# A change to a kernel

A Trainium2 kernel in Tile for eight cores. Each change is traced through the code before it is run; then its result is given, and at the end why.

## The inputs

From the reference program:

~~~python
D_MODEL = 1024
BATCH = 1
SEQ = 1024
DEPTH = 2
N_MIXERS = 2
N_A_LAYERS = (DEPTH + 1) // 2
N_B_LAYERS = DEPTH // 2
A_HEADS = 16
A_HEAD_DIM = 64
A_WIDTH = A_HEADS * A_HEAD_DIM
DILATION_PAIRS = ((128, 1), (512, 4), (2048, 16))
N_DIL = len(DILATION_PAIRS)
A_QBLOCK = 128
A_IN_COLS = N_DIL * 3 * A_WIDTH + A_WIDTH
SSM_INNER = 2 * D_MODEL
SSM_HEAD_DIM = 64
SSM_HEADS = SSM_INNER // SSM_HEAD_DIM
SSM_STATE = 128
SSM_GROUPS = 4
SSM_CONV = 5
SSM_CHUNK = 128
SSM_CONV_DIM = SSM_INNER + 2 * SSM_GROUPS * SSM_STATE
SSM_IN_COLS = SSM_INNER + SSM_CONV_DIM + 2 * SSM_HEADS
DEEPNORM_ALPHA = (2 * DEPTH) ** 0.25
DEEPNORM_BETA = (8 * DEPTH) ** -0.25
LN_EPS = 1e-5
RMS_EPS = 1e-5
kernel_name = "hybrid_dilated_attn_ssd_encoder"
_drawn_inputs = setup_float32
def setup_float32(seed: int = 0) -> dict:
    key = jax.random.key(0)
    ks = jax.random.split(key, 20)
    f32 = jnp.float32
    nrm = lambda k, shape, scale: jax.random.normal(k, shape, f32) * scale
    x = jax.random.normal(ks[0], (BATCH, SEQ, D_MODEL), f32)
    c = jax.random.normal(ks[1], (BATCH, D_MODEL), f32)
    ada_w = nrm(ks[2], (DEPTH, D_MODEL, 3 * D_MODEL), D_MODEL ** -0.5)
    ada_b = nrm(ks[3], (DEPTH, 3 * D_MODEL), 0.02)
    ln_g = 1.0 + nrm(ks[4], (DEPTH, D_MODEL), 0.02)
    ln_b = nrm(ks[5], (DEPTH, D_MODEL), 0.02)
    a_w_in = nrm(ks[6], (N_A_LAYERS, D_MODEL, A_IN_COLS), D_MODEL ** -0.5)
    a_w_out = nrm(ks[7], (N_A_LAYERS, A_WIDTH, D_MODEL), DEEPNORM_BETA * A_WIDTH ** -0.5)
    b_w_in = nrm(ks[8], (N_B_LAYERS, D_MODEL, SSM_IN_COLS), D_MODEL ** -0.5)
    b_conv_w = nrm(ks[9], (N_B_LAYERS, SSM_CONV, SSM_CONV_DIM), SSM_CONV ** -0.5)
    b_conv_b = nrm(ks[10], (N_B_LAYERS, SSM_CONV_DIM), 0.02)
    dt0 = jnp.exp(jax.random.uniform(ks[11], (N_B_LAYERS, 2, SSM_HEADS), f32,
                                     math.log(1e-3), math.log(1e-1)))
    b_dt_bias = dt0 + jnp.log(-jnp.expm1(-dt0))
    b_a_log = jnp.log(jax.random.uniform(ks[12], (N_B_LAYERS, 2, SSM_HEADS), f32, 1.0, 16.0))
    b_d = 1.0 + nrm(ks[13], (N_B_LAYERS, SSM_HEADS), 0.02)
    b_norm_w = 1.0 + nrm(ks[14], (N_B_LAYERS, SSM_INNER), 0.02)
    b_w_out = nrm(ks[15], (N_B_LAYERS, SSM_INNER, D_MODEL), DEEPNORM_BETA * SSM_INNER ** -0.5)
    return {"x": x, "c": c, "ada_w": ada_w, "ada_b": ada_b, "ln_g": ln_g, "ln_b": ln_b,
            "a_w_in": a_w_in, "a_w_out": a_w_out,
            "b_w_in": b_w_in, "b_conv_w": b_conv_w, "b_conv_b": b_conv_b,
            "b_dt_bias": b_dt_bias, "b_a_log": b_a_log, "b_d": b_d,
            "b_norm_w": b_norm_w, "b_w_out": b_w_out}
def setup_float32(seed=0):
    import zlib
    import numpy as np
    out = dict(_drawn_inputs(seed))
    spreads = {}
    factors = {'ada_b': 4.64, 'b_conv_b': 8.0, 'b_d': 8.0, 'b_norm_w': 8.0}
    for name, (base, spread) in spreads.items():
        noise = np.random.default_rng([zlib.crc32(name.encode()), seed]).standard_normal(out[name].shape)
        drawn = base * np.exp(spread * noise) if base else spread * noise
        out[name] = __import__('jax').numpy.asarray(drawn.astype(out[name].dtype))
    for name, factor in factors.items():
        out[name] = (out[name] * factor).astype(out[name].dtype)
    return out
def setup_inputs():
    return {k: jnp.asarray(v).astype(jnp.bfloat16) for k, v in setup_float32(0).items()}
~~~

## The kernel

This version passes the check below. Parts that the changes do not touch are left out, as marked.

~~~python
import numpy as np
import ml_dtypes
import concourse.bass as bass
from concourse import mybir
from concourse.replica_groups import get_cc_xor_peer_info
AF = mybir.ActivationFunctionType
ALU = mybir.AluOpType
AX = mybir.AxisListType
BF = mybir.dt.bfloat16
F32 = mybir.dt.float32
ALL = ("core_a", "core_b", "hbm")
GROUPS = [list(range(8))]
ALPHA = 4.0 ** 0.25
NEG = -1.0e30
def input_shard_spec():
    return {
        "ada_w": (None, None, ALL),
        "ada_b": (None, ALL),
        "b_norm_w": (None, ALL),
        "b_d": (None, ALL),
        "b_dt_bias": (None, None, ALL),
        "b_a_log": (None, None, ALL),
    }
# ... lines 24 to 44 left out
class _InOrder:
    def __init__(self, tc, eng):
        self.tc, self.eng = tc, eng
    def __getattr__(self, name):
        fn = getattr(self.eng, name)
        def call(*a, **k):
            r = fn(*a, **k)
            self.tc.keep_in_program_order(r)
            return r
        return call
def kernel(tc, ins, outs):
    nc = tc.nc
    VP, SP_, PP = _InOrder(tc, nc.vector), _InOrder(tc, nc.scalar), _InOrder(tc, nc.tensor)
# ... lines 58 to 63 left out
    V, S, PE, GP = nc.vector, nc.scalar, nc.tensor, nc.gpsimd
    with tc.sbuf_pool(name="persist", bufs=1) as pp, tc.tile_pool(name="dram", bufs=1, space=bass.MemoryType.DRAM) as dram:
# ... lines 66 to 69 left out
        masks = pp.tile([128, 5, 128], BF, name="masks")
        ident = masks[:, 0, :]
        m_le, m_ge, m_gt, m_lt = (masks[:, i, :] for i in (1, 2, 3, 4))
        prow = pp.tile([16, 128], BF, name="prow")
        prow2 = pp.tile([18, 128], BF, name="prow2")
        woa = pp.tile([128, 8, 1024], BF, name="woa")
        wob = pp.tile([128, 16, 1024], BF, name="wob")
        wz = pp.tile([128, 8, 264], BF, name="wz")
        wx = pp.tile([128, 8, 512], BF, name="wx")
        xown = pp.tile([128, 1024], BF, name="xown")
        g0b = pp.tile([128, 1024], BF, name="g0b")
        b0b = pp.tile([128, 1024], BF, name="b0b")
        par = pp.tile([128, 32], F32, name="par")
        modc = pp.tile([128, 2, 24], F32, name="modc")
        sm8 = pp.tile([128, 24], F32, name="sm8")
        diag = pp.tile([128, 20, 128], BF, name="diag")
        cvp = pp.tile([128, 24], F32, name="cvp")
        DI = pp.tile([128, 4, 128], BF, name="DI")
        G1 = pp.tile([128, 8], F32, name="G1")
        B1 = pp.tile([128, 8], F32, name="B1")
        ones = pp.tile([128, 128], BF, name="ones")
        crow = pp.tile([24, 128], BF, name="crow")
        smb = pp.tile([128, 20], BF, name="smb")
        nrm = pp.tile([128, 1024], BF, name="nrm")
        grow = pp.tile([128, 2, 1024], BF, name="grow")
        h1T = [pp.tile([128, 2, 128], BF, name=f"h1T{i}") for i in range(4)]
        def rsqrt(dst, src, pool, nm):
            mh = pool.tile([128, 1], F32, name=nm)
            V.memset(mh[:], -0.5)
            GP.tensor_tensor(out=dst, in0=src, in1=mh[:], op=ALU.pow)
        with tc.sbuf_pool(name="phA", bufs=1) as pa, tc.psum_pool(name="psg", bufs=4) as psg:
            hT = pa.tile([128, 8, 1024], BF, name="hT")
            qh = [pa.tile([128, 3, 1024], BF, name=f"q{h}") for h in range(2)]
            kh = [pa.tile([128, 3, 1024], BF, name=f"k{h}") for h in range(2)]
            wA = pa.tile([128, 8, 10, 128], BF, name="wA")
            adaw1 = pa.tile([128, 8, 384], BF, name="adaw1")
            biasT = pa.tile([128, 2, 640], BF, name="biasT")
            slp = pa.tile([128, 6], F32, name="slp")
            early_cm = tc.sbuf_pool(name="early", bufs=1)
            pe_ = early_cm.__enter__()
            adaw0 = pe_.tile([128, 8, 384], BF, name="adaw0")
            xs = pe_.tile([128, 8, 1024], BF, name="xs")
            dists = pe_.tile([128, 384], BF, name="dists")
            def ld(out, in_):
                tc.keep_in_program_order(nc.sync.dma_start(out=out, in_=in_))
# ... lines 115 to 120 left out
            warm = pa.tile([128, 1], F32, name="warm")
# ... lines 122 to 127 left out
            epsc = pa.tile([128, 1], F32, name="epsc")
            V.memset(epsc[:], 1e-5)
            aI = pa.tile([128, 2, 128], BF, name="aI")
# ... lines 131 to 135 left out
            pt = ps1.tile([128, 64], BF, name="ip")
            PE.transpose(pt[:, 0:14], prow[0:14, :], masks[0:14, 0, 0:14])
            V.tensor_copy(out=par[:, 0:14], in_=pt[:, 0:14])
            cth = pa.tile([128, 8], F32, name="cth")
            S.activation(out=cth[:], in_=par[:, 0:8], func=AF.Tanh, scale=0.5)
            cnd2 = pa.tile([128, 8], F32, name="cnd2")
            V.scalar_tensor_tensor(out=cnd2[:], in0=cth[:], scalar=1.0, in1=par[:, 0:8], op0=ALU.add, op1=ALU.mult)
            cnd = pa.tile([128, 8], BF, name="cnd")
            V.tensor_scalar(out=cnd[:], in0=cnd2[:], scalar1=0.5, scalar2=None, op0=ALU.mult)
            def mod(l, adw, after=None):
                mps = ps1.tile([128, 4], F32, name="ip")
# ... lines 147 to 150 left out
                mloc = pa.tile([128, 3], F32, name=f"mloc{l}")
                V.tensor_tensor(out=mloc[:], in0=mps[:, 0:3], in1=par[:, 8 + 3 * l:11 + 3 * l], op=ALU.add)
                mall = pa.tile([128, 8, 3], F32, name=f"mall{l}")
                with tc.collective(replica_groups=GROUPS, shared_outs=[mall[:]], sems=1) as cc:
                    inc = cc.remote_dma_broadcast_einops(mall[:], mloc[:], remote_sem=cc.sems[0], repeat="R p f -> S p R f")
                    if after is not None:
                        with tc.issue_after(cc.last_trigger.ins):
                            after(mloc)
                    cc.wait_inc(cc.sems[0], inc, acquire=[mall[:]])
                (V if l else VP).tensor_copy(out=modc[:, l, :], in_=mall[:].rearrange("p a b -> p (a b)"))
                (V if l else VP).tensor_scalar(out=modc[:, l, 8:16], in0=modc[:, l, 8:16], scalar1=1.0, scalar2=None, op0=ALU.add)
                return mall
            def hold(mloc):
                GP.tensor_copy(out=wA[:, 0, :, 0:1], in_=mloc[:, 0:1].unsqueeze(1).broadcast_to((128, 10, 1)))
                for g in (1, 2):
                    for h in range(2):
                        GP.memset(qh[h][64 - 64 * h:128 - 64 * h, g, :], 0.0)
                        GP.memset(kh[h][64 - 64 * h:128 - 64 * h, g, :], 0.0)
                for h in range(2):
                    GP.memset(kh[h][64 - 64 * h:65 - 64 * h, :, :], 1.0)
            def hold1(mloc):
                GP.tensor_copy(out=woa[:, 0, 0:1], in_=mloc[:, 0:1])
                GP.tensor_copy(out=wob[:, :, 0:1], in_=mloc[:, 0:1].unsqueeze(1).broadcast_to((128, 16, 1)))
# ... lines 174 to 176 left out
            def load_w(b):
                ld(wA[:, :, b, :], wAv[:, :, bass.ds(pid * 128 + b * 1024, 128)])
# ... lines 179 to 200 left out
            for k in range(8):
                tps[k] = (psg if k % 2 == 0 else ps1).tile([128, 8, 128], BF, name="g" if k % 2 == 0 else "ip")
                for t in range(8):
                    PE.transpose(tps[k][:, t, :], xs[:, t, k * 128:(k + 1) * 128], ident)
            def hT_half(k, hf):
                cs = slice(hf * 512, (hf + 1) * 512)
                src = tps[k][:].rearrange("p a b -> p (a b)")[:, cs]
                if k in (0, 1, 3, 4, 6):
                    VP.tensor_scalar(out=hT[:, k, cs], in0=src, scalar1=modc[:, 0, 8 + k:9 + k], scalar2=modc[:, 0, k:k + 1], op0=ALU.mult, op1=ALU.add)
                else:
                    SP_.activation(out=hT[:, k, cs], in_=src, func=AF.Identity, scale=modc[:, 0, 8 + k:9 + k], bias=modc[:, 0, k:k + 1])
# ... lines 212 to 223 left out
            vw = pl.tile([128, 3, 8, 256], BF, name="vw")
            mrow = pl.tile([65, 3, 1024], BF, name="mrow")
            GP.memset(vw[:, :, :, 64:192], 2.0)
            GP.memset(mrow[:], 0.0)
            def proj_half(b, hf):
                ip = ps1.tile([128, 512], F32, name="ip")
                for n, k in enumerate((1, 2, 0, 5, 3, 7, 4, 6)):
                    PE.matmul(ip[:], lhsT=wA[:, k, b, :], rhs=hT[:, k, hf * 512:(hf + 1) * 512], start=(n == 0), stop=(n == 7))
                return ip
            BANKS1 = [[[0, 7], [1, 2], [3, 4], [5, 6]], [[0, 1], [2, 3], [4, 5], [6, 7]], [[0, 1, 2, 3], [4, 5, 6, 7]]]
            BANKS2 = [[[4, 5], [0, 1], [2, 3], [6, 7]], BANKS1[1], BANKS1[2]]
            def tile_rows(ap, g, t):
                if g == 0:
                    return ap[:, t * 128:(t + 1) * 128]
                if g == 1:
                    r, b = divmod(t, 2)
                    return ap.rearrange("p (i r) -> p r i", r=4)[:, r, b * 128:(b + 1) * 128]
                return ap.rearrange("p (i r) -> p r i", r=8)[:, t, :]
            def win(g, t):
                if g == 0:
                    lo, hi = max(0, 128 * t - 64), min(1024, 128 * t + 192)
                    return lo, hi, lo - (128 * t - 64)
                if g == 1:
                    b = t % 2
                    lo, hi = (0, 192) if b == 0 else (64, 256)
                    return lo, hi, lo - (128 * b - 64)
                return 0, 128, 0
            def win_cols(ap, g, t):
                lo, hi, _ = win(g, t)
                if g == 0:
                    return ap[:, lo:hi]
                if g == 1:
                    return ap.rearrange("p (i r) -> p r i", r=4)[:, t // 2, lo:hi]
                return ap.rearrange("p (i r) -> p r i", r=8)[:, t, :]
            def score(g, tl, h, stat, mov, bias=True):
                bk = psg.tile([128, 512], F32, name="g")
                rng, o = [], 0
                for t in tl:
                    lo, hi, off = win(g, t)
                    rng.append((o, o + hi - lo, (0, 256, 512)[g] + off))
                    o += hi - lo
                if not bias:
                    pass
                elif len({(b - a, f) for a, b, f in rng}) == 1:
                    W, f = rng[0][1], rng[0][2]
                    PE.matmul(bk[:, 0:o].rearrange("p (a b) -> p a b", a=len(tl)), lhsT=ident,
                              rhs=biasT[:, h, f:f + W].unsqueeze(1).broadcast_to((128, len(tl), W)),
                              start=True, stop=False, skip_group_check=True)
                else:
                    for a, b, f in rng:
                        PE.matmul(bk[:, a:b], lhsT=ident, rhs=biasT[:, h, f:f + b - a], start=(a == 0), stop=False, skip_group_check=True)
                for (a, b, _), t in zip(rng, tl):
                    PE.matmul(bk[:, a:b], lhsT=tile_rows(stat, g, t), rhs=win_cols(mov, g, t), start=(not bias and a == 0), stop=(t == tl[-1]), skip_group_check=True)
                return bk, rng, o
            mt = pl.tile([128, 2, 3, 8], F32, name="mt")
            mtb = pl.tile([128, 48], BF, name="mtb")
            def max_bank(g, tl):
                for h in range(2):
                    bk, rng, o = score(g, tl, h, qh[h][:, g, :], kh[h][:, g, :], False)
                    for (a, b, f), t in zip(rng, tl):
                        junk = pl.tile([128, 256], BF, name="junk", bufs=2)
                        V.tensor_tensor_reduce(out=junk[:, 0:b - a], in0=bk[:, a:b], in1=biasT[:, h, f:f + b - a], scale=1.0, scalar=-3.0e38,
                                               op0=ALU.add, op1=ALU.max, accum_out=mt[:, h, g, t:t + 1])
            def qk_half(g, qi, hf):
                ip = proj_half(3 * g + qi, hf)
                cs = slice(hf * 512, (hf + 1) * 512)
                if qi == 0:
                    S.activation(out=qh[0][0:64, g, cs], in_=ip[0:64, :], func=AF.Copy, scale=0.125)
                    S.activation(out=qh[1][64:128, g, cs], in_=ip[64:128, :], func=AF.Copy, scale=0.125)
                else:
                    S.activation(out=kh[0][0:64, g, cs], in_=ip[0:64, :], func=AF.Copy)
                    V.tensor_copy(out=kh[1][64:128, g, cs], in_=ip[64:128, :])
            def v_quad(g, t0):
                ip = ps1.tile([128, 512], F32, name="ip")
                for ti in range(4):
                    for k in range(8):
                        PE.matmul(ip[:, ti * 128:(ti + 1) * 128], lhsT=tile_rows(hT[:, k, :], g, t0 + ti), rhs=wA[:, k, 3 * g + 2, :],
                                  start=(k == 0), stop=(k == 7))
                src = ip[:].rearrange("p (t h d) -> p t h d", t=4, h=2)
                S.activation(out=vw[:, g, t0:t0 + 4, 0:64], in_=src[:, :, 0, :], func=AF.Copy)
                S.activation(out=vw[:, g, t0:t0 + 4, 192:256], in_=src[:, :, 1, :], func=AF.Copy)
            gcol = pl.tile([128, 2, 8], BF, name="gcol")
            g16 = pl.tile([16, 128], BF, name="g16")
            gdr = dram.tile([16, 128], BF, name="gdr")
# ... lines 308 to 311 left out
            for g in range(2):
                for i_ in range(4):
                    qk_half(g + 1, *halves[i_])
                    max_bank(g, BANKS1[g][i_])
                    if g == 0 and i_ == 1:
                        mall1 = mod(1, adaw1, hold1)
                        ld(woa[:], ins["a_w_out"][0].rearrange("(k p) e -> p k e", p=128))
# ... lines 319 to 321 left out
                    if g == 1 and i_ == 2:
                        GP.tensor_copy(out=gcol[:, 0, :], in_=modc[:, 0, 16:24])
                        GP.tensor_copy(out=gcol[:, 1, :], in_=mall1[:].rearrange("p a b -> p (a b)")[:, 16:24])
                        gt = psg.tile([16, 128], BF, name="g")
                        PE.transpose(gt[:], gcol[:].rearrange("p l k -> p (l k)"), ident)
# ... lines 327 to 329 left out
            tg = pl.tile([128, 1024], BF, name="tg")
            sg = pl.tile([128, 1024], BF, name="sg")
            for hf in range(2):
                ip = proj_half(9, hf)
                cs = slice(hf * 512, (hf + 1) * 512)
                S.activation(out=tg[:, cs], in_=ip[:], func=AF.Tanh, scale=0.5)
                if hf == 1:
                    tc.keep_in_program_order(S.preload_act_table_set("natural_log_exp_and_others"))
                V.scalar_tensor_tensor(out=sg[:, cs], in0=tg[:, cs], scalar=1.0, in1=ip[:], op0=ALU.add, op1=ALU.mult)
            max_bank(2, BANKS1[2][0])
            max_bank(2, BANKS1[2][1])
            v_quad(0, 0)
            v_quad(0, 4)
            mTp = psg.tile([48, 128], BF, name="g")
            VP.tensor_copy(out=mtb[:], in_=mt[:].rearrange("p h g t -> p (h g t)"))
            PE.transpose(mTp[:], mtb[:], ident)
            mTn = pl.tile([48, 128], BF, name="mTn")
# ... lines 347 to 350 left out
            nmt = pl.tile([65, 1024], BF, name="nmt")
            nm = pl.tile([65, 1024], BF, name="nm")
# ... lines 353 to 356 left out
            for h in range(2):
                r = 64 - 64 * h
                ld(out=qh[h][r:r + 1, :, :], in_=nm[r:r + 1, :].unsqueeze(1).broadcast_to((1, 3, 1024)))
            ld(wz[:, :, 256:260], bwv[:, :, bass.ds(pid * 4 + 5120, 4)])
            ld(wz[:, :, 260:264], bwv[:, :, bass.ds(pid * 4 + 5152, 4)])
            ld(wz[:, :, 0:256], bwv[:, :, bass.ds(pid * 256, 256)])
            ld(wx[:, :, 0:256], bwv[:, :, bass.ds(pid * 256 + 2048, 256)])
            ld(wx[:, :, 256:384], bwv[:, :, bass.ds(grp * 128 + 4096, 128)])
            ld(wx[:, :, 384:512], bwv[:, :, bass.ds(grp * 128 + 4608, 128)])
            for t, nm_ in ((g0b, "ln_g"), (b0b, "ln_b")):
                ld(t[:], ins[nm_][0:1, :].broadcast_to((128, 1024)))
            pt = psg.tile([128, 64], BF, name="g")
            PE.transpose(pt[:, 0:18], prow2[0:18, :], masks[0:18, 0, 0:18])
            VP.tensor_copy(out=par[:, 14:32], in_=pt[:, 0:18])
            cp = psg.tile([128, 64], BF, name="g")
# ... lines 372 to 378 left out
            VP.tensor_tensor(out=B1[:], in0=par[:, 22:30], in1=modc[:, 1, 8:16], op=ALU.mult)
            VP.tensor_tensor(out=B1[:], in0=B1[:], in1=modc[:, 1, 0:8], op=ALU.add)
            for k in range(8):
                (VP if k < 5 else GP).tensor_tensor(out=woa[:, k, :], in0=woa[:, k, :], in1=grow[:, 0, :], op=ALU.mult)
            for k in range(6):
                (GP if k < 6 else VP).tensor_tensor(out=wob[:, k, :], in0=wob[:, k, :], in1=grow[:, 1, :], op=ALU.mult)
            for g in (1, 2):
                for t0 in (0, 4):
# ... lines 387 to 390 left out
            ACC = [[ps2.tile([128, 512], F32, name=f"acc{h}{i}") for i in range(2)] for h in range(2)]
            started = set()
            def pv(g, t, h, P):
# ... lines 394 to 400 left out
                elif g == 1:
                    r = t // 2
                    for bnk in range(2):
                        a, b2 = max(lo, bnk * 128), min(hi, bnk * 128 + 128)
                        if a < b2:
                            segs.append((bnk, lambda T, a=a, b2=b2, bnk=bnk: T.rearrange("p (i r) -> p r i", r=4)[:, r, a - bnk * 128:b2 - bnk * 128], P[:, a - lo:b2 - lo]))
                else:
                    for bnk in range(2):
                        segs.append((bnk, lambda T: T.rearrange("p (i r) -> p r i", r=8)[:, t, :], P[:, bnk * 64:(bnk + 1) * 64]))
                for bnk, of, rhs in segs:
                    PE.matmul(of(ACC[h][bnk][:]), lhsT=vw[:, g, t, 128 * h:128 * h + 128], rhs=rhs,
                              start=((bnk, h) not in started), stop=False, skip_group_check=True)
                    started.add((bnk, h))
            for g in (2, 1, 0):
                for tl in BANKS2[g]:
                    for h in range(2):
                        by_dve = h == 1 and tl != [6, 7]
                        bk, rng, o = score(g, tl, h, kh[h][:, g, :], qh[h][:, g, :], not by_dve)
                        p_ = pl.tile([128, 512], BF, name="p", bufs=6)
                        if by_dve:
                            sc = pl.tile([128, 512], F32, name="sc", bufs=3)
                            if len({(b - a, f) for a, b, f in rng}) == 1:
                                W, f = rng[0][1], rng[0][2]
                                V.tensor_tensor(out=sc[:, 0:o].rearrange("p (a b) -> p a b", b=W), in0=bk[:, 0:o].rearrange("p (a b) -> p a b", b=W),
                                                in1=biasT[:, h, f:f + W].unsqueeze(1).broadcast_to((128, len(tl), W)), op=ALU.add)
                            else:
                                for a, b, f in rng:
                                    V.tensor_tensor(out=sc[:, a:b], in0=bk[:, a:b], in1=biasT[:, h, f:f + b - a], op=ALU.add)
                        S.activation(out=p_[:, 0:o], in_=(sc if by_dve else bk)[:, 0:o], func=AF.Exp)
                        for (a, b, _), t in zip(rng, tl):
                            pv(g, t, h, p_[:, a:b])
            yT = pl.tile([128, 1024], BF, name="yT")
            yw = pl.tile([128, 1024], BF, name="ywt")
            rz = pl.tile([128, 1024], BF, name="rz")
            lnz = pl.tile([128, 1024], F32, name="lnz")
            for hf in range(2):
                cs = slice(hf * 512, (hf + 1) * 512)
                S.activation(out=lnz[0:64, cs], in_=ACC[0][hf][64:128, :], func=AF.Ln)
                S.activation(out=lnz[64:128, cs], in_=ACC[1][hf][0:64, :], func=AF.Ln)
                S.activation(out=rz[:, cs], in_=lnz[:, cs], func=AF.Exp, scale=-1.0)
                VP.tensor_tensor(out=yw[0:64, cs], in0=ACC[0][hf][0:64, :], in1=sg[0:64, cs], op=ALU.mult)
                VP.tensor_tensor(out=yw[64:128, cs], in0=ACC[1][hf][64:128, :], in1=sg[64:128, cs], op=ALU.mult)
                VP.tensor_tensor(out=yT[:, cs], in0=yw[:, cs], in1=rz[:, cs], op=ALU.mult)
            for k in range(9, 16):
                VP.tensor_tensor(out=wob[:, k, :], in0=wob[:, k, :], in1=grow[:, 1, :], op=ALU.mult)
            def busy(n, bank):
                for _ in range(n):
                    PP.matmul(bank[:], lhsT=ident, rhs=woa[:, 0, 0:256], start=True, stop=True, skip_group_check=True)
            yR = pl.tile([128, 8, 128], BF, name="yR")
            with tc.collective(replica_groups=GROUPS, shared_outs=[yR[:]], sems=1) as cc:
                inc = cc.remote_dma_broadcast_einops(yR[:], yT[:].rearrange("p (s f) -> p s f", s=8), remote_sem=cc.sems[0],
                                                     rearrange="R p S f -> S p R f")
                cc.wait_inc(cc.sems[0], inc, acquire=[yR[:]])
            ops = [psg.tile([128, 256], F32, name="g") for _ in range(4)]
            ps2_cm.__exit__(None, None, None)
# ... lines 456 to 462 left out
            st = pl.tile([128, 4, 6], F32, name="st")
# ... lines 464 to 467 left out
            spare = ps3.tile([128, 256], F32, name="t")
            busy(17, spare)
            mv = pl.tile([128, 2], F32, name="mv")
            VP.bn_aggr(out=mv[:], in_=st[:])
            lv = pl.tile([128, 1], F32, name="lv")
            S.activation(out=lv[:], in_=mv[:, 1:2], func=AF.Ln, bias=epsc[:])
            rstd = pl.tile([128, 1], F32, name="rstd")
            S.activation(out=rstd[:], in_=lv[:], func=AF.Exp, scale=-0.5)
            nmr = pl.tile([128, 1], F32, name="nmr")
            VP.scalar_tensor_tensor(out=nmr[:], in0=mv[:, 0:1], scalar=-1.0, in1=rstd[:], op0=ALU.mult, op1=ALU.mult)
            for qd in range(4):
                src = ops[qd][:]
                dst = nrm[:, qd * 256:(qd + 1) * 256]
                if qd % 2 == 0:
                    VP.tensor_scalar(out=dst, in0=src, scalar1=rstd[:], scalar2=nmr[:], op0=ALU.mult, op1=ALU.add)
                else:
                    S.activation(out=dst, in_=src, func=AF.Identity, scale=rstd[:], bias=nmr[:])
            for q in range(4):
                tp = ps3.tile([128, 2, 128], BF, name="t")
# ... lines 487 to 489 left out
                for i in range(2):
                    k = q * 2 + i
                    if q % 2 == 0:
                        VP.tensor_scalar(out=h1T[q][:, i, :], in0=tp[:, i, :], scalar1=G1[:, k:k + 1], scalar2=B1[:, k:k + 1], op0=ALU.mult, op1=ALU.add)
                    else:
                        S.activation(out=h1T[q][:, i, :], in_=tp[:, i, :], func=AF.Identity, scale=G1[:, k:k + 1], bias=B1[:, k:k + 1])
            spare = psg.tile([128, 256], F32, name="g")
# ... lines 497 to 499 left out
        with tc.sbuf_pool(name="phB", bufs=1, reuse_waits="tile") as pb, tc.psum_pool(name="pq", bufs=2) as pq:
            Hb = pb.tile([128, 4, 8, 2, 128], BF, name="H")
            H = [Hb[:, i] for i in range(4)]
            with tc.collective(replica_groups=GROUPS, shared_outs=[Hb[:]], sems=4) as cc:
                incs = [cc.remote_dma_broadcast_einops(H[i].rearrange("p r k s -> p r (k s)"), h1T[i][:].rearrange("p k s -> p (k s)"),
                                                       remote_sem=cc.sems[i], repeat="R p f -> S p R f") for i in range(4)]
                for i in range(4):
                    cc.wait_inc(cc.sems[i], incs[i], acquire=[H[i]])
            def busy2(n):
                bank = pq.tile([128, 512], F32, name="ip", bufs=3)
                for _ in range(n):
                    PP.matmul(bank[:], lhsT=ident, rhs=nrm[:, 0:512], start=True, stop=True, skip_group_check=True)
            busy2(11)
            ax1 = pb.tile([128, 1024], F32, name="ax1")
            g1b = pb.tile([128, 1024], BF, name="g1b")
            b1b = pb.tile([128, 1024], BF, name="b1b")
            ld(out=g1b[:], in_=ins["ln_g"][1:2, :].broadcast_to((128, 1024)))
            ld(out=b1b[:], in_=ins["ln_b"][1:2, :].broadcast_to((128, 1024)))
            for i in range(20):
                VP.tensor_scalar(out=diag[:, i, :], in0=ident, scalar1=cvp[:, i:i + 1], scalar2=None, op0=ALU.mult)
            for h in range(4):
                VP.tensor_scalar(out=DI[:, h, :], in0=ident, scalar1=sm8[:, 16 + h:17 + h], scalar2=None, op0=ALU.mult)
            xpad = pb.tile([128, 4, 1028], BF, name="xpad")
            V.memset(xpad[:, :, 0:2], 0.0)
            V.memset(xpad[:, :, 1026:1028], 0.0)
            dtp = pq.tile([128, 8, 8], F32, name="lp", bufs=3)
            first = [pq.tile([128, 512], F32, name="ip", bufs=3) for n in range(3)]
            def xbc(ip, j, hf, ks):
                for k in ks:
                    PE.matmul(ip[:], lhsT=wx[:, k, j * 128:(j + 1) * 128], rhs=H[k // 2][:, hf * 4:hf * 4 + 4, k % 2, :], start=(k == 0), stop=(k == 7))
            for q in range(4):
                ks = (2 * q, 2 * q + 1)
                for c in range(8):
                    for k in ks:
                        PE.matmul(dtp[:, c, :], lhsT=H[q][:, c, k % 2, :], rhs=wz[:, k, 256:264], start=(c == 0 and k == 0), stop=(c == 7 and k == 7), skip_group_check=True)
                for n, j in enumerate((2, 3, 0)):
                    xbc(first[n], j, 0, ks)
            dt = pb.tile([128, 8, 8], F32, name="dt")
            dta = pb.tile([128, 2, 64], F32, name="dta")
            acb = pb.tile([128, 8, 8], BF, name="acb")
            dtv = dt[:].rearrange("p a b -> p (a b)")
            VP.tensor_tensor(out=dt[:], in0=dtp[:], in1=sm8[:, 0:8].unsqueeze(1).broadcast_to((128, 8, 8)), op=ALU.add)
            S.activation(out=dta[:, 0, :], in_=dtv, func=AF.Abs)
            S.activation(out=dta[:, 0, :], in_=dta[:, 0, :], func=AF.Exp, scale=-1.0)
            S.activation(out=dta[:, 1, :], in_=dta[:, 0, :], func=AF.Ln, bias=1.0)
            VP.scalar_tensor_tensor(out=dtv, in0=dtv, scalar=0.0, in1=dta[:, 1, :], op0=ALU.max, op1=ALU.add)
            VP.tensor_tensor(out=acb[:], in0=dt[:], in1=sm8[:, 8:16].unsqueeze(1).broadcast_to((128, 8, 8)), op=ALU.mult)
            acv = acb[:].rearrange("p c (d h) -> p c d h", d=2)
            odm = [m_le, m_ge]
            sdm = [m_gt, m_lt]
            def evac(ip, j, hf):
                dst = xpad[:, j, 2 + hf * 512:2 + (hf + 1) * 512]
                if hf == 0 or j in (0, 3):
                    V.tensor_copy(out=dst, in_=ip[:])
                else:
                    S.activation(out=dst, in_=ip[:], func=AF.Copy)
            for n, j in enumerate((2, 3, 0)):
                if n % 2 == 0:
                    V.tensor_copy(out=xpad[:, j, 2:514], in_=first[n][:])
                else:
                    S.activation(out=xpad[:, j, 2:514], in_=first[n][:], func=AF.Copy)
            dps = pq.tile([128, 3, 64], F32, name="tp", bufs=2)
# ... lines 562 to 568 left out
            dec = pb.tile([128, 3, 64], F32, name="dec")
            S.activation(out=dec[:], in_=dps[:], func=AF.Exp)
            wst = pb.tile([128, 64], F32, name="wst")
            V.tensor_tensor(out=wst[:], in0=dec[:, 1, :], in1=dtv, op=ALU.mult)
            Lx = pb.tile([128, 8, 2, 512], BF, name="Lx")
            def seg(c, d):
                A = pb.tile([128, 4, 128], BF, name="A", bufs=6)
                (GP if (2 * c + d) % 3 == 2 else V).tensor_tensor(
                    out=A[:], in0=sdm[d].unsqueeze(1).broadcast_to((128, 4, 128)),
                    in1=acv[:, c, d, :].unsqueeze(2).broadcast_to((128, 4, 128)), op=ALU.mult)
                lp = pq.tile([128, 512], F32, name="lp", bufs=3)
                for h in range(4):
                    PE.matmul(lp[:, h * 128:(h + 1) * 128], lhsT=A[:, h, :], rhs=odm[d], start=True, stop=True)
                return S.activation(out=Lx[:, c, d, :], in_=lp[:], func=AF.Exp)
            lst = [(c, d) for c in range(8) for d in range(2)]
            def cols(j, hf):
                ip = pq.tile([128, 512], F32, name="ip", bufs=3)
                xbc(ip, j, hf, range(8))
                evac(ip, j, hf)
            xc = pb.tile([128, 4, 1024], BF, name="xc")
            def conv(j, a, b):
                cp = pq.tile([128, 512], F32, name="ip", bufs=3)
                for t in range(5):
                    PE.matmul(cp[:, 0:b - a], lhsT=diag[:, j * 5 + t, :], rhs=xpad[:, j, a + t:b + t], start=(t == 0), stop=(t == 4))
                with tc.issue_after(last_exp.ins):
                    S.activation(out=xc[:, j, a:b], in_=cp[:, 0:b - a], func=AF.Silu, bias=cvp[:, 20 + j:21 + j])
            for n in range(4):
                if n < 2:
                    cols(*((1, 0), (2, 1))[n])
                for c, d in lst[4 * n:4 * n + 4]:
                    last_exp = seg(c, d)
            def conv_v(j, a, b):
                acc = pb.tile([128, 384], F32, name="cacc", bufs=2)
                V.tensor_scalar(out=acc[:, 0:b - a], in0=xpad[:, j, a:b], scalar1=cvp[:, j * 5:j * 5 + 1], scalar2=None, op0=ALU.mult)
                for t in range(1, 5):
                    V.scalar_tensor_tensor(out=acc[:, 0:b - a], in0=xpad[:, j, a + t:b + t], scalar=cvp[:, j * 5 + t:j * 5 + t + 1], in1=acc[:, 0:b - a],
                                           op0=ALU.mult, op1=ALU.add)
                with tc.issue_after(last_exp.ins):
                    S.activation(out=xc[:, j, a:b], in_=acc[:, 0:b - a], func=AF.Silu, bias=cvp[:, 20 + j:21 + j])
            for j in (2, 3):
                conv(j, 0, 384)
            cols(3, 1)
            cols(0, 1)
            for j in (0, 1):
                conv_v(j, 0, 384)
            V.tensor_tensor(out=ax1[:], in0=nrm[:], in1=g0b[:], op=ALU.mult)
            V.tensor_tensor(out=ax1[:], in0=ax1[:], in1=b0b[:], op=ALU.add)
            V.tensor_scalar(out=ax1[:], in0=ax1[:], scalar1=ALPHA, scalar2=None, op0=ALU.mult)
            for k in range(6, 9):
                VP.tensor_tensor(out=wob[:, k, :], in0=wob[:, k, :], in1=grow[:, 1, :], op=ALU.mult)
            xn = pb.tile([128, 8, 384], BF, name="xn")
            xdt = pb.tile([128, 8, 512], BF, name="xdt")
            St = pb.tile([128, 8, 512], BF, name="St")
            Hs = pb.tile([128, 8, 2, 256], BF, name="Hs")
            dt4 = dt[:].rearrange("p c (d h) -> p c d h", d=2)
            ws4 = wst[:].rearrange("p (c d h) -> p c d h", c=8, d=2)
            xsts = {}
            def chunk_x(c, eng=None):
                cs = slice(c * 128, (c + 1) * 128)
                tp = pq.tile([128, 3, 128], BF, name="tp", bufs=2)
                for j in range(3):
                    PE.transpose(tp[:, j, :], xc[:, j, cs], ident)
                if c < 3:
                    V.tensor_copy(out=xn[:, c, :], in_=tp[:].rearrange("p a b -> p (a b)"))
                else:
                    S.activation(out=xn[:, c, :], in_=tp[:].rearrange("p a b -> p (a b)"), func=AF.Copy)
                xv4 = xn[:, c, 0:256].rearrange("p (h q) -> p h q", h=4).unsqueeze(1).broadcast_to((128, 2, 4, 64))
                xsts[c] = pb.tile([128, 2, 4, 64], BF, name="xst", bufs=3)
                (eng or V).tensor_tensor(out=xsts[c][:], in0=xv4, in1=ws4[:, c, :, :].unsqueeze(3).broadcast_to((128, 2, 4, 64)), op=ALU.mult)
            def chunk_s(c):
                sp = pq.tile([128, 512], F32, name="lp", bufs=3)
                PE.matmul(sp[:], lhsT=xn[:, c, 256:384], rhs=xsts.pop(c)[:].rearrange("p d h q -> p (d h q)"), start=True, stop=True)
                S.activation(out=St[:, c, :], in_=sp[:], func=AF.Copy)
            def mix(c):
                xv4 = xn[:, c, 0:256].rearrange("p (h q) -> p h q", h=4).unsqueeze(1).broadcast_to((128, 2, 4, 64))
                GP.tensor_tensor(out=xdt[:, c, :].rearrange("p (d h q) -> p d h q", d=2, h=4), in0=xv4,
                                 in1=dt4[:, c, :, :].unsqueeze(3).broadcast_to((128, 2, 4, 64)), op=ALU.mult)
            def cbl(c):
                cs = slice(c * 128, (c + 1) * 128)
                cb = pq.tile([128, 128], F32, name="tp", bufs=2)
                PE.matmul(cb[:], lhsT=xc[:, 2, cs], rhs=xc[:, 3, cs], start=True, stop=True)
                cbm = pb.tile([128, 2, 128], BF, name="cbm", bufs=2)
                V.tensor_tensor(out=cbm[:], in0=cb[:].unsqueeze(1).broadcast_to((128, 2, 128)), in1=masks[:, 1:3, :], op=ALU.mult)
                Lv = Lx[:, c, :, :].rearrange("p d (h l) -> p d h l", h=4)
                V.tensor_tensor(out=Lv, in0=Lv, in1=cbm[:].unsqueeze(2).broadcast_to((128, 2, 4, 128)), op=ALU.mult)
            def entering(c, d):
                p = (c - 1, c + 1)[d]
                if p < 0 or p > 7:
                    return None
                if p in (0, 7) and p == (0, 7)[d]:
                    return St[:, p, d * 256:(d + 1) * 256]
                return Hs[:, c, d, :]
            def step(c, d, eng=False):
                cn = (c + 1, c - 1)[d]
                src = entering(c, d)
                tm = pb.tile([128, 4, 64], BF, name=f"tm{d}", bufs=2)
                (GP if eng else V).tensor_tensor(out=tm[:], in0=src.rearrange("p (h q) -> p h q", h=4),
                                in1=dec[:, 2, c * 8 + d * 4:c * 8 + d * 4 + 4].unsqueeze(2).broadcast_to((128, 4, 64)), op=ALU.mult)
                (GP if eng else V).tensor_tensor(out=Hs[:, cn, d, :], in0=tm[:].rearrange("p h q -> p (h q)"), in1=St[:, c, d * 256:(d + 1) * 256], op=ALU.add)
            for c in range(3):
                chunk_x(c, GP if c < 2 else V)
            for c in range(3):
                chunk_s(c)
                if c > 0:
                    step(c, 0)
            for a, b in ((640, 1024), (384, 640)):
                for j in (2, 3):
                    conv(j, a, b)
            for c in range(3):
                mix(c)
            for c in (4, 3):
                cbl(c)
            for c in (5, 2, 6):
                cbl(c)
            cols(1, 1)
            for c in (1, 7, 0):
                cbl(c)
            for a, b in ((640, 1024), (384, 640)):
                for j in (0, 1):
                    conv(j, a, b)
            sz = pb.tile([128, 8, 256], BF, name="sz")
            def zcol(c):
                zp = pq.tile([128, 256], F32, name="ip", bufs=3)
                for k in range(8):
                    PE.matmul(zp[:], lhsT=H[k // 2][:, c, k % 2, :], rhs=wz[:, k, 0:256], start=(k == 0), stop=(k == 7))
                S.activation(out=sz[:, c, :], in_=zp[:], func=AF.Silu)
            pending = [4, 3, 5, 2, 6, 1, 7, 0]
            def znext():
                if pending:
                    zcol(pending.pop(0))
            chunk_x(7)
            chunk_x(6)
            znext()
            chunk_s(7)
            chunk_x(5)
            znext()
            chunk_s(6)
            step(6, 1)
            chunk_x(4)
            mix(4)
            chunk_s(5)
            step(5, 1)
            chunk_x(3)
            mix(3)
            znext()
# ... lines 714 to 717 left out
            pay = pb.tile([128, 8, 258], BF, name="pay")
            ss = pb.tile([128, 8], F32, name="ss")
            later = {4: [(3, 0)], 3: [(4, 1)], 5: [(4, 0)], 2: [(3, 1)], 6: [(5, 0)], 1: [(2, 1)], 7: [(6, 0)], 0: [(1, 1)]}
            tos, ygs = {}, {}
            def stage_a(c):
                for cc_, d in later[c]:
                    step(cc_, d, d == 1 and cc_ < 4)
                cs = slice(c * 128, (c + 1) * 128)
                dirs = [d for d in range(2) if entering(c, d) is not None]
                yo = pq.tile([128, 512], F32, name="lp", bufs=3)
                for d in dirs:
                    PE.matmul(yo[:, d * 256:(d + 1) * 256], lhsT=xc[:, 3, cs], rhs=entering(c, d), start=True, stop=True, skip_group_check=True)
                to = pb.tile([128, 512], BF, name="to", bufs=3)
                a, b = 4 * dirs[0], 4 * dirs[-1] + 4
                V.tensor_tensor(out=to[:, 64 * a:64 * b].rearrange("p (e q) -> p e q", q=64), in0=yo[:, 64 * a:64 * b].rearrange("p (e q) -> p e q", q=64),
                                in1=dec[:, 0, c * 8 + a:c * 8 + b].unsqueeze(2).broadcast_to((128, b - a, 64)), op=ALU.mult)
                tos[c] = [to[:, 256 * d:256 * d + 256] for d in dirs]
            def stage_b(c):
                to = tos.pop(c)
                yp = pq.tile([128, 256], F32, name="ip", bufs=3)
                for h in range(4):
                    hs = slice(h * 64, (h + 1) * 64)
                    PE.matmul(yp[:, hs], lhsT=DI[:, h, :], rhs=xn[:, c, hs], start=(h == 0), stop=False, skip_group_check=True)
                    for d in range(2):
                        PE.matmul(yp[:, hs], lhsT=Lx[:, c, d, h * 128:(h + 1) * 128], rhs=xdt[:, c, d * 256 + h * 64:d * 256 + (h + 1) * 64],
                                  start=False, stop=False, skip_group_check=True)
                for n, o in enumerate(to):
                    PE.matmul(yp[:], lhsT=ident, rhs=o, start=False, stop=(n == len(to) - 1), skip_group_check=True)
                ygs[c] = pb.tile([128, 256], BF, name="yg", bufs=3)
                V.tensor_tensor(out=ygs[c][:], in0=yp[:], in1=sz[:, c, :], op=ALU.mult)
            def stage_c(c):
                yg = ygs.pop(c)
                tp = pq.tile([128, 2, 128], BF, name="tp", bufs=2)
                for j in range(2):
                    PE.transpose(tp[:, j, :], yg[:, j * 128:(j + 1) * 128], ident)
                for j in range(2):
                    S.activation(out=pay[:, c, j * 128:(j + 1) * 128], in_=tp[:, j, :], func=AF.Identity, scale=par[:, 30 + j:31 + j])
                sq = pb.tile([128, 256], BF, name="sq", bufs=2)
                S.activation(out=sq[:], in_=yg[:], func=AF.Square, accum_out=ss[:, c:c + 1])
# ... lines 757 to 769 left out
            yB = pb.tile([128, 8, 258], BF, name="xpad")
            with tc.collective(replica_groups=GROUPS, shared_outs=[yB[:]], sems=1) as cc:
                inc = cc.remote_dma_broadcast_einops(yB[:], pay[:], remote_sem=cc.sems[0], rearrange="R p S f -> S p R f")
                cc.wait_inc(cc.sems[0], inc, acquire=[yB[:]])
            eps2 = pb.tile([128, 1], F32, name="eps2")
            V.memset(eps2[:], 1e-5)
            sst = pb.tile([128, 1], F32, name="sst")
            rs = pb.tile([128, 1], F32, name="rs")
# ... lines 778 to 780 left out
            r2 = pb.tile([128, 1024], F32, name="r2")
            st2 = pb.tile([128, 3, 6], F32, name="st2")
            for n, (a, b) in enumerate(((0, 512), (512, 896), (896, 1024))):
                op = pq.tile([128, 512], F32, name="lp", bufs=3)
                for R in range(8):
                    for j in range(2):
                        PP.matmul(op[:, 0:b - a], lhsT=yB[:, R, j * 128:(j + 1) * 128], rhs=wob[:, 2 * R + j, a:b], start=(R == 0 and j == 0), stop=(R == 7 and j == 1))
                VP.scalar_tensor_tensor(out=r2[:, a:b], in0=op[:, 0:b - a], scalar=rs[:], in1=ax1[:, a:b], op0=ALU.mult, op1=ALU.add)
                VP.bn_stats(out=st2[:, n, :], in_=r2[:, a:b])
            n2 = pb.tile([128, 1024], BF, name="n2")
            mv2 = pb.tile([128, 2], F32, name="mv2")
            VP.bn_aggr(out=mv2[:], in_=st2[:])
            VP.scalar_tensor_tensor(out=n2[:, 0:512], in0=r2[:, 0:512], scalar=mv2[:, 0:1], in1=g1b[:, 0:512], op0=ALU.subtract, op1=ALU.mult)
            rstd2 = pb.tile([128, 1], F32, name="rstd2")
            S.activation(out=sst[:], in_=mv2[:, 1:2], func=AF.Ln, bias=eps2[:])
            S.activation(out=rstd2[:], in_=sst[:], func=AF.Exp, scale=-0.5)
            nmr2 = pb.tile([128, 1], F32, name="nmr2")
            VP.scalar_tensor_tensor(out=nmr2[:], in0=mv2[:, 0:1], scalar=-1.0, in1=rstd2[:], op0=ALU.mult, op1=ALU.mult)
            o2 = pb.tile([128, 1024], BF, name="o2")
            S.activation(out=n2[:, 512:1024], in_=r2[:, 512:1024], func=AF.Identity, scale=rstd2[:], bias=nmr2[:])
            VP.scalar_tensor_tensor(out=o2[:, 0:512], in0=n2[:, 0:512], scalar=rstd2[:], in1=b1b[:, 0:512], op0=ALU.mult, op1=ALU.add)
            VP.tensor_tensor(out=n2[:, 512:1024], in0=n2[:, 512:1024], in1=g1b[:, 512:1024], op=ALU.mult)
            VP.tensor_tensor(out=o2[:, 512:1024], in0=n2[:, 512:1024], in1=b1b[:, 512:1024], op=ALU.add)
            fin = Hb[:].rearrange("p a r k s -> p (a r k s)").rearrange("p (r f) -> p r f", r=8)
            with tc.collective(replica_groups=GROUPS, shared_outs=[fin], sems=2) as cc:
                for arm in tc.SwitchCoreId([mybir.EngineType.Pool]):
                    rank = arm.logical % 8
                    to = get_cc_xor_peer_info(arm.logical, rank, node_id_4=arm.node_id_4)
                    mask, eng = 0, 8
                    for bit in range(16):
                        if to.peer_dma_mask >> bit & 1 and mask.bit_count() < eng:
                            mask |= 1 << bit
                    assert mask.bit_count() == eng
                    for hf in range(2):
                        cs = slice(hf * 512, (hf + 1) * 512)
                        cc.remote_dma(fin[:, rank, cs], o2[:, cs], remote_sem=cc.sems[hf], pid=to.peer_pid,
                                      routing_id=to.peer_routing_id, dma_engine_mask=mask)
                    if rank == 0:
                        for hf in range(2):
                            cc.wait_inc(cc.sems[hf], 8 * eng, acquire=[fin[:, :, hf * 512:(hf + 1) * 512]])
            ov = out.rearrange("(r p) d -> p r d", p=128)
            for hf in range(2):
                cs = slice(hf * 512, (hf + 1) * 512)
                nc.sync.dma_start(out=ov[:, :, cs], in_=fin[:, :, cs])
~~~

## The check

Each version is built for the chip and then run in the instruction-level simulator with its race detector on. The run must end, and the outputs must be finite and agree with the reference within bounds. A version can fail by a data race, a semaphore race, a deadlock, NaN or inf, wrong values, a read of memory that it has not written, or a refusal by the build. The simulator fills memory that was never written with NaN and refuses most reads of bytes that still belong to an earlier tile. Tile gives a tile its slot at its first write; tiles of one tag take their slots in the order in which the code first writes them, while other ready work may be reordered; a deadlock over slots is found when the kernel is built.

## Change 1, to the kernel above

~~~diff
--- before.py
+++ after.py
@@ -414,7 +414,7 @@
             for g in (2, 1, 0):
                 for tl in BANKS2[g]:
                     for h in range(2):
-                        by_dve = h == 1 and tl != [6, 7]
+                        by_dve = (h == 1 or (g > 0 and tl in BANKS2[g][1::2])) and tl != [6, 7]
                         bk, rng, o = score(g, tl, h, kh[h][:, g, :], qh[h][:, g, :], not by_dve)
                         p_ = pl.tile([128, 512], BF, name="p", bufs=6)
                         if by_dve:
@@ -439,7 +439,9 @@
                 S.activation(out=lnz[64:128, cs], in_=ACC[1][hf][0:64, :], func=AF.Ln)
                 S.activation(out=rz[:, cs], in_=lnz[:, cs], func=AF.Exp, scale=-1.0)
                 VP.tensor_tensor(out=yw[0:64, cs], in0=ACC[0][hf][0:64, :], in1=sg[0:64, cs], op=ALU.mult)
-                VP.tensor_tensor(out=yw[64:128, cs], in0=ACC[1][hf][64:128, :], in1=sg[64:128, cs], op=ALU.mult)
+                (VP if hf else GP).tensor_tensor(out=yw[64:128, cs], in0=ACC[1][hf][64:128, :], in1=sg[64:128, cs], op=ALU.mult)
+            for hf in range(2):
+                cs = slice(hf * 512, (hf + 1) * 512)
                 VP.tensor_tensor(out=yT[:, cs], in0=yw[:, cs], in1=rz[:, cs], op=ALU.mult)
             for k in range(9, 16):
                 VP.tensor_tensor(out=wob[:, k, :], in0=wob[:, k, :], in1=grow[:, 1, :], op=ALU.mult)
@@ -608,9 +610,9 @@
             for j in (2, 3):
                 conv(j, 0, 384)
             cols(3, 1)
-            cols(0, 1)
             for j in (0, 1):
                 conv_v(j, 0, 384)
+            cols(0, 1)
             V.tensor_tensor(out=ax1[:], in0=nrm[:], in1=g0b[:], op=ALU.mult)
             V.tensor_tensor(out=ax1[:], in0=ax1[:], in1=b0b[:], op=ALU.add)
             V.tensor_scalar(out=ax1[:], in0=ax1[:], scalar1=ALPHA, scalar2=None, op0=ALU.mult)
@@ -666,14 +668,14 @@
                                 in1=dec[:, 2, c * 8 + d * 4:c * 8 + d * 4 + 4].unsqueeze(2).broadcast_to((128, 4, 64)), op=ALU.mult)
                 (GP if eng else V).tensor_tensor(out=Hs[:, cn, d, :], in0=tm[:].rearrange("p h q -> p (h q)"), in1=St[:, c, d * 256:(d + 1) * 256], op=ALU.add)
             for c in range(3):
-                chunk_x(c, GP if c < 2 else V)
+                chunk_x(c, GP if c == 1 else V)
+            for a, b in ((640, 1024), (384, 640)):
+                for j in (2, 3):
+                    conv(j, a, b)
             for c in range(3):
                 chunk_s(c)
                 if c > 0:
                     step(c, 0)
-            for a, b in ((640, 1024), (384, 640)):
-                for j in (2, 3):
-                    conv(j, a, b)
             for c in range(3):
                 mix(c)
             for c in (4, 3):
@@ -795,14 +797,16 @@
             S.activation(out=sst[:], in_=mv2[:, 1:2], func=AF.Ln, bias=eps2[:])
             S.activation(out=rstd2[:], in_=sst[:], func=AF.Exp, scale=-0.5)
             nmr2 = pb.tile([128, 1], F32, name="nmr2")
+            o2 = pb.tile([128, 1024], BF, name="o2")
+            VP.scalar_tensor_tensor(out=o2[:, 0:256], in0=n2[:, 0:256], scalar=rstd2[:], in1=b1b[:, 0:256], op0=ALU.mult, op1=ALU.add)
             VP.scalar_tensor_tensor(out=nmr2[:], in0=mv2[:, 0:1], scalar=-1.0, in1=rstd2[:], op0=ALU.mult, op1=ALU.mult)
-            o2 = pb.tile([128, 1024], BF, name="o2")
             S.activation(out=n2[:, 512:1024], in_=r2[:, 512:1024], func=AF.Identity, scale=rstd2[:], bias=nmr2[:])
-            VP.scalar_tensor_tensor(out=o2[:, 0:512], in0=n2[:, 0:512], scalar=rstd2[:], in1=b1b[:, 0:512], op0=ALU.mult, op1=ALU.add)
+            VP.scalar_tensor_tensor(out=o2[:, 256:512], in0=n2[:, 256:512], scalar=rstd2[:], in1=b1b[:, 256:512], op0=ALU.mult, op1=ALU.add)
             VP.tensor_tensor(out=n2[:, 512:1024], in0=n2[:, 512:1024], in1=g1b[:, 512:1024], op=ALU.mult)
             VP.tensor_tensor(out=o2[:, 512:1024], in0=n2[:, 512:1024], in1=b1b[:, 512:1024], op=ALU.add)
+            PIECES = ((0, 256), (256, 512), (512, 1024))
             fin = Hb[:].rearrange("p a r k s -> p (a r k s)").rearrange("p (r f) -> p r f", r=8)
-            with tc.collective(replica_groups=GROUPS, shared_outs=[fin], sems=2) as cc:
+            with tc.collective(replica_groups=GROUPS, shared_outs=[fin], sems=3) as cc:
                 for arm in tc.SwitchCoreId([mybir.EngineType.Pool]):
                     rank = arm.logical % 8
                     to = get_cc_xor_peer_info(arm.logical, rank, node_id_4=arm.node_id_4)
@@ -811,14 +815,12 @@
                         if to.peer_dma_mask >> bit & 1 and mask.bit_count() < eng:
                             mask |= 1 << bit
                     assert mask.bit_count() == eng
-                    for hf in range(2):
-                        cs = slice(hf * 512, (hf + 1) * 512)
-                        cc.remote_dma(fin[:, rank, cs], o2[:, cs], remote_sem=cc.sems[hf], pid=to.peer_pid,
+                    for n, (a, b) in enumerate(PIECES):
+                        cc.remote_dma(fin[:, rank, a:b], o2[:, a:b], remote_sem=cc.sems[n], pid=to.peer_pid,
                                       routing_id=to.peer_routing_id, dma_engine_mask=mask)
                     if rank == 0:
-                        for hf in range(2):
-                            cc.wait_inc(cc.sems[hf], 8 * eng, acquire=[fin[:, :, hf * 512:(hf + 1) * 512]])
+                        for n, (a, b) in enumerate(PIECES):
+                            cc.wait_inc(cc.sems[n], 8 * eng, acquire=[fin[:, :, a:b]])
             ov = out.rearrange("(r p) d -> p r d", p=128)
-            for hf in range(2):
-                cs = slice(hf * 512, (hf + 1) * 512)
-                nc.sync.dma_start(out=ov[:, :, cs], in_=fin[:, :, cs])
+            for a, b in PIECES:
+                nc.sync.dma_start(out=ov[:, :, a:b], in_=fin[:, :, a:b])
~~~

### Trace

1. Hunks in order.
 - Hunk 1: `by_dve` in the second score pass now also covers h=0 for g in (2, 1) when `tl` is in `BANKS2[g][1::2]`. It touches psg tag "g", pl tags "sc" (bufs 3) and "p" (bufs 6), and `biasT`.
 - Hunk 2: the `yw[64:128]` product goes to `GP` for hf=0. The `yT` products move to their own loop. It touches `ACC[1][0]`, `sg`, `yw`, `rz`.
 - Hunk 3: `cols(0, 1)` moves behind the two `conv_v(j, 0, 384)`. It touches pq tag "ip" and `xpad`.
 - Hunk 4: `chunk_x(0)` uses V for its `xst` product, and the four `conv` calls on j=2,3 move ahead of the `chunk_s` loop. It touches tags "ip", "lp", "xst".
 - Hunk 5: `o2[:, 0:512]` is split into 0:256 and 256:512, with the `o2` allocation earlier.
 - Hunks 6 and 7: the final collective has three pieces and three semaphores instead of two, and three output DMAs.

2. Hunk 1, which banks change. `BANKS1[2]` is `[[0,1,2,3],[4,5,6,7]]`, so for g=2 the slice `[1::2]` is `[[4,5,6,7]]`. For g=1 it is `[[2,3],[6,7]]`, and `tl != [6, 7]` removes the second. The new DVE cases are therefore (g=2, h=0, [4,5,6,7]) and (g=1, h=0, [2,3]).
 Case g=2: `win` gives (0, 128, 0), so `rng` is (0,128,512), (128,256,512), (256,384,512), (384,512,512). All have W=128 and f=512, so the set has length 1. The V operation has output `[128, 4, 128]`, and `biasT[:, 0, 512:640]` ends exactly at the 640 columns of `biasT`.
 Case g=1, tiles 2 and 3: t=2 gives b=0, window (0,192), off=64, f=320. t=3 gives b=1, window (64,256), off=0, f=256. `rng` is (0,192,320), (192,384,256), with differing f, so the per-segment branch runs: `biasT[:, 0, 320:512]` and `biasT[:, 0, 256:448]`. Both are in range, and o=384 covers every column that Exp reads.

3. Hunk 1, does the missing bias matmul leave the bank's bits wrong? With `bias=False`, `start=(not bias and a == 0)` is true only on the first score matmul of the bank. Later segments write disjoint columns without start, find their bits cleared and overwrite. The h=0 `nm` row is also needed: `qh[0][64:65]` carries `nm` and `kh[0][64:65]` is 1.0, exactly as h=1 has rows 0:1. That term comes through the matmul whichever engine adds the bias, so nothing is lost. The V add takes one PSUM tensor and one SBUF tensor, within the rule of at most one PSUM input.

4. Hunk 1, slots. "sc" is written by V and read by the same iteration's Exp on S. With the new cases, consecutive "sc" tiles come from h=0 then h=1 of one `tl`. The fourth write waits for the first Exp, whose only inputs are older. `bk` is released by the V add. No iteration needs a tile from a later one, so no slot cycle forms.

5. Hunk 2, first trip, hf=0. The line becomes `GP.tensor_tensor(out=yw[64:128, 0:512], in0=ACC[1][0][64:128, :], in1=sg[64:128, 0:512], op=ALU.mult)`. `GP` is bound by `V, S, PE, GP = nc.vector, nc.scalar, nc.tensor, nc.gpsimd`. Where does `ACC` live? It is built by `ps2.tile([128, 512], F32, name=f"acc{h}{i}")`. The opening of `ps2` is in left-out lines, but `PE.matmul(of(ACC[h][bnk][:]), ...)` writes it with TensorE, which can write PSUM only. So `ACC[1][0]` is a PSUM tile.
 The Trainium skill, on PSUM, says GpSimd has no PSUM read or write port, and that any GpSimd operation with a PSUM operand fails the compiler back end's verifier. Could Tile move the instruction elsewhere? The engine is named explicitly through `nc.gpsimd`, not left to an engine-agnostic call, so no choice remains. `(VP if hf else GP)` is evaluated in Python with hf=0, so the instruction is certain to be emitted, on all eight cores.
 The last trip, hf=1, picks `VP` and is legal.

6. Hunk 2, the rest. `yT` for hf=0 now follows both trips. It reads `yw[:, 0:512]`, written by VP on rows 0:64 and by the GP line on rows 64:128, and `rz[:, 0:512]`, written by S. All are in earlier program lines on tracked tiles. The reordering on VP delays work but removes no producer.

7. Hunk 3. `conv_v(j, 0, 384)` for j=0,1 reads at most `xpad[:, j, 4:388]` at t=4. Those columns come from the hf=0 evacuations: j=0 through `first[2]`, j=1 through `cols(1, 0)`. `cols(0, 1)` writes `xpad[:, 0, 514:1026]`, which is disjoint. Its later reader is `conv(0, 640, 1024)`, still after it. `last_exp` is set by the earlier `seg` loop. This closes.

8. Hunk 4. Do the moved convs have their columns? `conv(j, 640, 1024)` reads `xpad` up to 1028, and `conv(j, 384, 640)` up to 644. For j=2 the second half comes from `cols(2, 1)` and for j=3 from `cols(3, 1)`, both earlier; 1026:1028 is zeroed by memset. They write `xc[:, 2:4, 384:1024]`, while `chunk_x(0..2)` reads columns 0:384.
 Three `xst` tiles (bufs 3) are live before `chunk_s(0)`, as in the former order, and the convs take none. The convs' "ip" tiles are freed by their Silu, which waits for its own conv's matmuls and is queued behind `last_exp`. V on `chunk_x(0)` reads `xn` and `ws4` in SBUF, a legal operand pair.

9. Hunk 5. `o2[:, 0:256]` reads `n2[:, 0:256]`, `rstd2` and `b1b`. `n2[:, 0:512]` and `rstd2` are written before that line. The second piece reads 256:512, so 0:512 is covered once without overlap. `n2[:, 512:1024]` is written by S before its two V readers. Nothing dangling.

10. Hunks 6 and 7. Pieces are 256, 256 and 512 columns, summing to 1024. Each rank sends three DMAs to rank 0 with `eng`=8 engines, so each semaphore receives 8 ranks × 8 = 64, and each wait is `8 * eng` = 64. `sems=3` matches indices 0 to 2, one semaphore per piece. The acquires cover `fin[:, :, a:b]`, and the output DMAs read the same ranges, each a row run of at least 512 bytes. Counts and ranges agree.

11. Weighing. Every hunk except the second closes on its own lines. The second puts a PSUM tile as `in0` of a GpSimd `tensor_tensor` at hf=0. The operand is fixed in program text, independent of schedule and data, and is met before any simulation. The forecast is that the build refuses the kernel for a GpSimd access to PSUM.

Verdict before the run: the build refuses it (chance of passing: 2 in 100).

### Result

The version was refused by the build.

~~~text
ValueError: I-1241 (InstTensorTensor): ins[0], tensor 'acc10_997', is in PSUM, which the Pool engine (nc.gpsimd) cannot read or write, and the compiler refuses it. Issue this instruction on nc.vector or nc.scalar, or give it a tensor in SBUF
~~~

## Trying a fix

Step 5 of the trace already found this fault. The message's 'acc10_997' is `ACC[1][0]`, named by `name=f"acc{h}{i}"`, and its ins[0] is the `in0` of the `yw[64:128, cs]` product, which `(VP if hf else GP)` puts on the Pool engine at hf=0.

~~~diff
--- before.py
+++ after.py
@@ -440,5 +440,5 @@
                 S.activation(out=rz[:, cs], in_=lnz[:, cs], func=AF.Exp, scale=-1.0)
                 VP.tensor_tensor(out=yw[0:64, cs], in0=ACC[0][hf][0:64, :], in1=sg[0:64, cs], op=ALU.mult)
-                (VP if hf else GP).tensor_tensor(out=yw[64:128, cs], in0=ACC[1][hf][64:128, :], in1=sg[64:128, cs], op=ALU.mult)
+                VP.tensor_tensor(out=yw[64:128, cs], in0=ACC[1][hf][64:128, :], in1=sg[64:128, cs], op=ALU.mult)
             for hf in range(2):
                 cs = slice(hf * 512, (hf + 1) * 512)
~~~

With `VP` on both trips, no printed GpSimd instruction names a PSUM tile, and the product stands as in the passing kernel. The separate `yT` loop stays and needs no new slot. The patch adds no tile and no count. The remaining risk is a second fault that the refusal hid: a slot cycle from the moved `conv`, `conv_v` and `cols` calls against the in-order VP lines, or the three-piece final collective. Steps 7 to 10 found none, so a pass is likely. Chance of passing: 85 in 100.

The patched version passed the check.

The pass confirms that this refusal is gone and that no second fault hid behind it in the check; the patched version was not run on a chip. The patch removes the fault, puts the hf=0 `yw[64:128]` product back in the program order that `VP` gave it in the kernel before the change, and gives up its move to Pool. Copying `ACC[1][0][64:128, :]` to SBUF first might keep that share, untried. The other hunks ran only together.

## Why change 1 failed

The deciding rule is that the Pool engine can neither read nor write PSUM. The message says it, and the Trainium skill's page on PSUM says the same. The engine is chosen by Python while tracing, so no schedule avoids the refusal. In the kernel before the change, the product was issued on `VP` for both halves, and VectorE may read PSUM.

On a chip. The build refuses this version, so no program exists and nothing reaches a chip.

The trace in hindsight. The forecast was right and for the right cause. Step 5 decided it. The opening of `ps2` is left out, but the step inferred its memory from TensorE's only write target, and the message confirms PSUM.

Steps 1 and 10 are false in counting: "Hunks 6 and 7". The diff has six hunks; the `sems=3` edit lies in the fifth with the `o2` split, and the sends, waits and output DMAs are in the sixth. Step 7 is incomplete in naming `conv(0, 640, 1024)` as the later reader of `xpad[:, 0, 514:1026]`: `conv(0, 384, 640)` reads columns up to 644 and so reads part of it too, and it also comes later. Nothing in the verdict depends on either slip.

The patched version keeps the other five hunks and the separate `yT` loop and passed, which agrees with the closures of steps 2 to 4 and 7 to 10. Of step 6, the order of the `yT` loop ran as written, but with the hf=0 product for rows 64:128 on `VP` instead of `GP`.

To carry over. When a change moves an elementwise instruction to `nc.gpsimd`, including through a conditional engine choice, trace every operand to the pool that allocated it; one PSUM operand is enough for the build to refuse.
